# A change to a kernel

A Trainium2 kernel in raw Bass. Each change is traced through the code before it is run; then its result is given, and at the end why.

## The inputs

From the reference program:

~~~python
D_MODEL = 1024
BATCH = 1
SEQ = 128
DEPTH = 2
DEC_BATCH = 1
DEC_SEQ = 1024
PAST_LEN = 128
GRID_W = 64
HEAD_DIM = 64
D_POOL = D_MODEL // 4
D_ATTN = D_MODEL // 2
D_DELTA = D_MODEL // 4
D_MIX = D_POOL + D_ATTN + D_DELTA
POOL_WINDOWS = (2, 4, 8, 16)
N_POOL_GROUPS = 4
POOL_GROUP_DIM = D_POOL // N_POOL_GROUPS
N_Q_HEADS = D_ATTN // HEAD_DIM
N_KV_HEADS = 2
Q_PER_KV = N_Q_HEADS // N_KV_HEADS
D_KV = N_KV_HEADS * HEAD_DIM
N_DELTA_HEADS = D_DELTA // HEAD_DIM
CONV_K = 4
CHUNK = 64
Q_BLOCK = 128
ROPE_THETA = 10000.0
EPS = 1e-6
IN_WIDTHS = (D_POOL, D_POOL, D_ATTN, D_KV, D_KV, D_ATTN, 3 * D_DELTA, 2 * N_DELTA_HEADS, 2 * N_DELTA_HEADS, D_DELTA)
D_IN = sum(IN_WIDTHS)
kernel_name = "hybrid_pool_gqa_deltanet_diffusion_step"
~~~

The reference program's inputs, by name, type and shape:

~~~text
x_prompt: float32 [1, 128, 1024]
x_sample: float32 [1, 1024, 1024]
cache_attn_k: float32 [1, 2, 128, 2, 64]
cache_attn_v: float32 [1, 2, 128, 2, 64]
state_delta: float32 [1, 2, 2, 4, 64, 64]
c: float32 [1, 1024]
c_ctx: float32 [1024]
w_mod: float32 [2, 1024, 3072]
b_mod: float32 [2, 3072]
norm_pre: float32 [2, 1024]
norm_post: float32 [2, 1024]
w_in: float32 [2, 1024, 2832]
w_out: float32 [2, 1024, 1024]
pool_w: float32 [2, 4, 64, 64]
pool_scale: float32 [2, 256]
q_norm: float32 [2, 64]
k_norm: float32 [2, 64]
conv_w: float32 [2, 4, 768]
a_log: float32 [2, 2, 4]
dt_bias: float32 [2, 2, 4]
o_norm: float32 [2, 64]
~~~

## The kernel

This version passes the check below. Parts that the changes do not touch are left out, as marked.

~~~python
from contextlib import ExitStack
import math
import concourse.bass as bass
from concourse import mybir
F32 = mybir.dt.float32
F32R = mybir.dt.float32r
ALU = mybir.AluOpType
ACT = mybir.ActivationFunctionType
AX_X = mybir.AxisListType.X
AX_XY = mybir.AxisListType.XY
P = 128
DEPTH = 2
# ... lines 13 to 128 left out
def enter(nc, io, m, l, ctx, v, before=None):
# ... lines 130 to 173 left out
    ps, h_hi, z, zc, zu = m["ps"], v["h_hi"], m["z"], m["zc"], m["zu"]
# ... lines 175 to 247 left out
    def x_turn(pe, t):
# ... lines 249 to 251 left out
        for k in range(KD):
            last = nc.tensor.transpose(x_banks(t)[:, k, :], xn_tile(t)[:, P * k:P * k + P], m["ident"])
# ... lines 254 to 432 left out
    def vector(dve, last_half=None):
# ... lines 434 to 518 left out
        def mod_columns(part, bank):
            return (ps[:, bank, 2 * KD * part:2 * KD * part + 2 * KD].rearrange("p (j c) -> p j c", c=2),
# ... lines 521 to 621 left out
    def tensor(pe):
# ... lines 623 to 636 left out
        def mod_turn(n, bank):
            pe.wait_ge(mod_copied, n + 1)
            col = 8 * n if n < 4 else 8 * (n % 2)
            for j in range(4):
                last = nc.tensor.matmul(ps[:, bank, col + 2 * j:col + 2 * j + 2], mrow[n][:, P * j:P * j + P],
                                        m["masks"][:, M_SEL, 0:2], start=True, stop=True)
            last.then_inc(mod_turned, 1)
        def extra(n):
# ... lines 645 to 664 left out
            elif n == decay0 + 2:
                pe.wait_ge(decay_dve, 2)
                nc.tensor.transpose(ps[0:NT * 8, 6, 0:P], gc_mix[:].rearrange("p t x -> p (t x)"),
                                    m["ident"]).then_inc(rows_mm, 1)
            elif turn0 <= n < turn0 + NT:
# ... lines 670 to 676 left out
                for b in range(6):
                    last = nc.tensor.transpose(ps[:, 6 + b // 4, P * (b % 4):P * (b % 4) + P], conv_tile(t, b), m["ident"])
# ... lines 679 to 854 left out
POOL_BANKS = (0, 1, 2, 3, 6, 7)
# ... lines 856 to 868 left out
def mix_and_project(nc, io, m, l, more):
    with ExitStack() as ctx:
# ... lines 871 to 879 left out
        S = both("S", [P, S_CTX + 1, 2, HD])
# ... lines 881 to 894 left out
        ps, local, of = m["ps"], m["local"], m["of"]
# ... lines 896 to 942 left out
        def heads(bank, off=0):
            return ps[:, bank, off:off + 4 * CHUNK].rearrange("p (h e) -> p h e", e=CHUNK)
# ... lines 945 to 952 left out
        with nc.Block() as block:
# ... lines 954 to 997 left out
                    nc.gpsimd.tensor_tensor(split(kdb), k, by(m["ekd"]), ALU.mult)
                    nc.gpsimd.tensor_tensor(split(qg), q, by(m["eg"]), ALU.mult).then_inc(scaled, 1)
                def diagonal(j, d):
                    if j >= 2:
                        pool.wait_ge(p_out[d], j - 1)
                    nc.gpsimd.tensor_tensor(
                        diag[d][:, j % 2], local[:, L_ID, :].unsqueeze(1).unsqueeze(1).broadcast_to([P, 2, 2, CHUNK]),
                        m["egl"][:, :, turn_tile(j), d, :].unsqueeze(3).broadcast_to([P, 2, 2, CHUNK]),
                        ALU.mult).then_inc(diag_done, 1)
                def mask_level(j, i):
                    for d in range(2):
                        if j >= 1:
                            pool.wait_ge(x_mm[d], 5 * (j - 1) + i)
                        nc.gpsimd.tensor_tensor(by_pair(later(flat(ML[d][:, i - 1]), i, d)),
                                                later_pairs(EA[d][:, j % 3, :, 0].rearrange("p a n i -> p a (n i)"), i, d),
                                                level_mask(i, d), ALU.mult).then_inc(ml_done, 1)
                def first_level(j):
                    for d in range(2):
                        pool.wait_ge(ea_out, 2 * j + d + 1)
                        if j >= 2:
                            pool.wait_ge(uw_mm[d], j - 1)
                        nc.gpsimd.tensor_tensor(pairs(TR[d][:, j % 2, 1]), EA[d][:, j % 3, :, 0], first_mask(d), ALU.mult)
                    pool.drain()
                    for d in range(2):
                        r0 = TR[d][:, j % 2, 1]
                        nc.gpsimd.tensor_tensor(r0, local[:, L_ID, :].unsqueeze(1).broadcast_to([P, 4, CHUNK]), r0,
                                                ALU.subtract).then_inc(r0_done, 1)
                first_level(0)
                mask_level(0, 1)
                pool.wait_ge(pool_mm, 6)
                for j in range(STEPS):
                    mask_level(j, 2)
                    scale_tokens(j, 0)
                    mask_level(j, 3)
                    scale_tokens(j, 1)
                    mask_level(j, 4)
                    for d in range(2):
                        diagonal(j, d)
                    if j + 1 < STEPS:
                        first_level(j + 1)
                        mask_level(j + 1, 1)
                attn["gpsimd"](pool)
                out["gpsimd"](pool, nxt)
                if nxt:
                    nxt["gpsimd"](pool)
            @block.tensor
            def _(pe):
                def block_products(bank, i, lhs, rhs):
                    for h in range(NDH):
                        for c in range(2):
                            for b in range(2):
                                r, n = half_rows(c, b), HALF * h + HALF // 2 * b
                                out = by_block(ps[r, bank, n:n + HALF // 2], i)
                                last = nc.tensor.matmul(out, lhs(r, h, slice(HALF * b, HALF * b + HALF)),
                                                        rhs(r, h, b), start=True, stop=True)
                    return last
                def last_level(bank, to, lhs, rhs):
                    for h in range(NDH):
                        for c in range(2):
                            last = nc.tensor.matmul(ps[half_rows(c, to), bank, 4 * HALF + HALF * h:5 * HALF + HALF * h],
                                                    lhs(half_rows(c, 1 - to), h), rhs(half_rows(c, 1 - to), h), start=True, stop=True)
                    return last
                def gqp_products(j, d):
                    jj = j % 2
                    U, W = UW[d][:, 0], UW[d][:, 1]
                    tiles = [(c, par) for par in range(2) for c in range(2)]
                    def out(c, par, x, n):
                        return ps[rows(par), 6 + c, P * x + CHUNK * n:P * x + CHUNK * n + CHUNK]
                    for n in range(2):
                        for c, par in tiles:
                            r, h = rows(c), 2 * n + par
                            nc.tensor.matmul(beside(out(c, par, 0, n), out(c, par, 2, n)), W[r, h, :],
                                             beside(EA[d][r, j % 3, par, 1, n, :], kdb[d][r, jj, h, :]), start=True, stop=True,
                                             skip_group_check=True)
                        for c, par in tiles:
                            r, h = rows(c), 2 * n + par
                            nc.tensor.matmul(out(c, par, 0, n), qg[d][r, jj, h, :], local[r, L_ID, :], start=False, stop=True,
                                             skip_group_check=True)
                        for c, par in tiles:
                            r, h = rows(c), 2 * n + par
# ... lines 1078 to 1085 stand in the diff
                        for i in range(4):
                            last = nc.tensor.transpose(ps[:, 4, P * i:P * i + P], token_blocks(t, 2 * (1 - i // 2) + i % 2), m["ident"])
                        last.then_inc(kq_mm, 1)
                    elif name == "gram":
                        pe.wait_ge(kq_out, j + 1)
                        for n in range(2):
                            for c in range(2):
                                for par in range(2):
                                    tk = slice(CHUNK * c, CHUNK * c + CHUNK)
                                    last = nc.tensor.matmul(
                                        ps[rows(c), 4 + par, 0:2 * P].rearrange("p (x y) -> p x y", x=2)[:, :, CHUNK * n:CHUNK * n + CHUNK],
                                        KQ[rows(par), jj, n, tk], KQ[rows(par), jj, n::2, tk], start=True, stop=True,
                                        skip_group_check=True)
                        last.then_inc(gram_mm, 1)
                    elif name[0] == "x":
                        i = int(name[1])
                        for d in range(2):
                            if i == 1:
                                pe.wait_ge(t0_out, 2 * j + d + 1)
                                if j == 0:
                                    pe.wait_ge(y_zeroed, 1)
                            else:
                                pe.wait_ge(y_out[d], 5 * j + i - 1)
                            cut = slice(HALF * d, HALF * d + HALF)
                            if i < 5:
                                pe.wait_ge(ml_done, 2 * (4 * j + i - 1) + d + 1)
                                last = block_products(d, i, lambda r, h, cols: ML[d][r, i - 1, h, cols],
                                                      lambda r, h, b: earlier(TR[d][r, jj, 0, h, HALF * b:HALF * b + HALF], i, d))
                            else:
                                last = last_level(d, 1 - d, lambda r, h: EA[d][r, j % 3, h // 2, 0, h % 2, HALF * (1 - d):HALF * (2 - d)],
                                                  lambda r, h: TR[d][r, jj, 0, h, cut])
                            last.then_inc(x_mm[d], 1)
                    elif name[0] == "y":
                        i = int(name[1])
                        for d in range(2):
                            pe.wait_ge(x_out[d], 5 * j + i)
                            if i >= 2:
                                pe.wait_ge(r_out[d], 4 * j + i - 1)
                            elif j >= 1:
                                pe.wait_ge(y_out[d], 5 * j)
                            if i < 5:
                                last = block_products(2 + d, i, lambda r, h, cols: TR[d][r, jj, 1, h, cols],
                                                      lambda r, h, b: by_block(X[d][r, h, HALF // 2 * b:HALF // 2 * b + HALF // 2], i))
                            else:
                                last = last_level(2 + d, d, lambda r, h: X[d][r, h, :],
                                                  lambda r, h: TR[d][r, jj, 1, h, HALF * (1 - d):HALF * (2 - d)])
                            last.then_inc(y_mm[d], 1)
                    elif name in ("uw0", "uw1"):
                        d = int(name[2])
                        pe.wait_ge(y_out[d], 5 * j + 5)
                        pe.wait_ge(scaled, 2 * j + d + 1)
                        if j >= 1:
                            if d == 0:
                                pe.wait_ge(au_out, j)
                            else:
                                pe.wait_ge(p_out[1], j)
                        def factor(r, h):
                            return TR[d][r, jj, 1, place(h), :]
                        for h in range(NDH):
                            for c in range(2):
                                r = rows(c)
                                v = token_blocks(t, 4 + h // 2)[r, HD * (h % 2):HD * (h % 2) + HD]
                                last = nc.tensor.matmul(ps[r, 6 + d, :].rearrange("p (x h e) -> p x h e", x=2, h=4)[:, :, h, :],
                                                        factor(r, h), beside(v, kgn[d][r, jj, h, :]), start=True, stop=True)
                        last.then_inc(uw_mm[d], 1)
                    elif name in ("gpq0", "gpq1"):
                        d = int(name[3])
                        if d == 0:
                            pe.wait_ge(uw_out[0], j + 1)
                            pe.wait_ge(uw_out[1], j + 1)
                        else:
                            pe.wait_ge(p_out[0], j + 1)
                        gqp_products(j, d).then_inc(gqp_mm[d], 1)
                    elif name == "au":
                        pe.wait_ge(p_out[1], j + 1)
                        for h in range(NDH):
                            for d in range(2):
                                for c in range(2):
                                    r = rows(c)
                                    last = nc.tensor.matmul(heads(6)[r, h, :], EA[d][r, j % 3, h % 2, 1, h // 2, :], UW[d][r, 0, h, :],
# ... lines 1166 to 1168 left out
                for n in range(2 * (T // GRP)):
# ... lines 1170 to 1172 left out
                    bank = POOL_BANKS[n]
                    lat = min(GRP, N_LAT - GRP * g)
                    last = nc.tensor.matmul(ps[:, bank, 0:lat], m["poolw"][:, b, :], zu[:, b, UPAD + GRP * g:UPAD + GRP * g + lat],
                                            start=True, stop=True)
                    if lat < GRP:
                        last = nc.tensor.matmul(ps[:, bank, lat:GRP], m["poolw"][:, b, :], zu[:, b, 2 * UPAD + N_LAT:2 * UPAD + T],
# ... lines 1179 to 1224 left out
            def _(act):
# ... lines 1226 to 1264 left out
                nc.scalar.activation(warm[:], m["ident"][:, 0:1], ACT.Exp)
# ... lines 1266 to 1389 left out
def attention(nc, io, m, l, ctx, memory, au_out, o_out, state_out_done):
# ... lines 1391 to 1410 left out
    ps, z, br, of = m["ps"], m["z"], m["br"], m["of"]
# ... lines 1412 to 1640 left out
    def query_turn(pe, p, i):
# ... lines 1642 to 1644 left out
        for blk in range(4):
            last = nc.tensor.transpose(ps[:, 7, P * blk:P * blk + P], qhh[:, n % 4, blk, :], m["ident"])
        last.then_inc(turned, 1)
    def key_turn(pe, j):
# ... lines 1649 to 1651 left out
        for g in range(NKV):
            for i in range(2):
                c = 256 * g + P * i
                last = nc.tensor.transpose(ps[:, K_BANKS[j], c:c + P], khl[:, 2 * j + i, g, :], m["ident"])
# ... lines 1656 to 1661 left out
    def tensor(pe, out, nxt):
        def work(item):
            if item[0] == "hi":
                query_turn(pe, *item[1:])
            elif item[0] == "lo":
# ... lines 1667 to 1670 left out
                for blk in range(4):
                    last = nc.tensor.transpose(ps[0:HD + 1, 7, P * blk:P * blk + P], ql[:, n % 4, blk, 0:HD + 1], m["ident"])
                last.then_inc(turned, 1)
            elif item[0] == "max":
                _, p, i, blk = item
                n, g = call_number[p, i, blk], i if p == 0 else PAIRS[p][1]
                bank = call_bank(n)
# ... lines 1678 to 1682 left out
                if p == 0:
                    for h in range(Q_PER_KV):
                        last = nc.tensor.matmul(ps[:, bank, P * h:P * h + P], QH[:, 0, g, P * h:P * h + P],
                                                KH[:, g, LAT_KEYS:N_KEYS], start=True, stop=True)
                else:
                    col = 256 * i + P * (blk % 2)
                    for c in range(3):
                        last = nc.tensor.matmul(ps[:, bank + c, 0:GRP], QH[:, p % 3, blk // 2, col:col + P],
# ... lines 1691 to 1710 left out
            elif item[0] == "o":
# ... lines 1712 to 1714 left out
                for b in range(2):
                    last = nc.tensor.transpose(ps[:, 7, P * b:P * b + P], of[:, t, P * b:P * b + P], m["ident"])
# ... lines 1717 to 1756 left out
    def vector(dve, out, nxt):
        def maximum(p, i, blk):
            n, a = call_number[p, i, blk], ASKS.index((p, i))
            bank = call_bank(n)
# ... lines 1761 to 1763 left out
            if p == 0:
                nc.vector.tensor_reduce(ql[:, a % 4, :, HD], ps[:, bank, :].rearrange("p (h c) -> p h c", c=P), AX_X,
                                        ALU.max).then_inc(mx_read, 1)
            else:
                nc.vector.tensor_reduce(ql[:, a % 4, blk, HD:HD + 1], ps[:, bank:bank + 3, 0:GRP], AX_XY,
# ... lines 1769 to 1857 left out
def project_out(nc, io, m, l, ctx, attn, more):
# ... lines 1859 to 1887 left out
    ps, br = m["ps"], m["br"]
# ... lines 1889 to 2052 left out
    def spread_rows(pe, q):
# ... lines 2054 to 2056 left out
        for b in range(2):
            col = 256 * (q % 2) + P * b
            last = nc.tensor.matmul(ps[:, 3, col:col + P], m["gcol"][:, l, 2 * i + b, c:c + 1].broadcast_to([P, P]), m["ident"],
# ... lines 2060 to 2099 left out
def build(nc, io):
    with ExitStack() as ctx:
# ... lines 2102 to 2105 left out
        m["ident"] = masks[:, M_ID, :]
        m["mhalf"] = sb("mhalf", [P, 96])
        m["ps"] = ctx.enter_context(nc.psum_tensor("ps", [P, 8, 512], F32))
# ... lines 2109 to 2234 left out
~~~

## The check

Each version is built for the chip and then run in the instruction-level simulator with its race detector on. The run must end, and the outputs must be finite and agree with the reference within bounds. A version can fail by a data race, a semaphore race, a deadlock, NaN or inf, wrong values, a read of memory that it has not written, or a refusal by the build. The simulator fills memory that was never written with NaN and refuses most reads of bytes that still belong to an earlier tile.

## Change 1, to the kernel above

~~~diff
--- before.py
+++ after.py
@@ -1078,8 +1078,12 @@
                             last = nc.tensor.matmul(out(c, par, 1, n), kdb[d][r, jj, h, :], U[r, h, :], start=True, stop=True,
                                                     skip_group_check=True)
                     return last
+                def keep_busy():
+                    nc.tensor.matmul(ps[:, 0, 256:384], m["ident"], m["ident"], start=True, stop=True)
                 def phase(j, name):
                     t, jj = turn_tile(j), j % 2
+                    if name[0] in "xy":
+                        keep_busy()
                     if name == "kq":
                         if j >= 1:
                             pe.wait_ge(ea_out, 2 * j)
~~~

### Trace

1. The diff has one place, inside the tensor-engine block.
   - It adds `keep_busy()`, one matmul with both operands `m["ident"]`. It writes `ps[:, 0, 256:384]` with start and stop True, with no semaphore wait and no increment.
   - `phase(j, name)` now calls it first when `name[0] in "xy"`, that is for x1..x5 and y1..y5 of every step. No semaphore, shape or SBUF buffer changes.

2. Is the operand pair legal? `m["ident"]` is `masks[:, M_ID, :]`, in SBUF, and already serves as moving operand in the transposes and in `spread_rows`. Stationary 128 by 128 and moving 128 by 128 give 128 fp32 columns on 128 partitions. Columns 256 to 383 are bytes 1024 to 1535 of bank 0, so one bank holds them. The identity is loaded long before this block, since earlier transposes read it. Nothing here gives the build a reason to refuse.

3. Do the written columns meet live values of the x products? `block_products(d, i, ...)` for d = 0 writes bank 0 at `n = HALF * h + HALF // 2 * b`. With CHUNK 64 and HALF 32 (half a chunk, as `HALF * b` slices show), the largest n is 96 + 16 = 112, ending at 128. `last_level` writes from `4 * HALF` = 128 to `5 * HALF + 96` = 256. So x results occupy columns 0 to 255, and the new write starts at 256. These bytes are disjoint.

4. Does start=True spoil an open accumulation? It clears the written bits of the whole bank on all four quadrants. Every x product has `start=True, stop=True`, so none of them adds to an earlier partial sum. A later start overwrites whatever the bits say. Values of the x levels therefore survive.

5. Who else uses bank 0 at the time? Take step j = 0, level i = 2.
   - Phase "x2", d = 0: the waits are `y_out[0]` >= 1 and `ml_done` >= 3, then products go into bank 0 and `last.then_inc(x_mm[0], 1)` brings x_mm[0] to 2. Then d = 1 goes into bank 1.
   - The evacuation of bank 0 starts on x_mm[0] = 2 and reports through x_out[0]. Its lines are left out, but TensorE cannot read PSUM and GPSIMD has no PSUM access, so the reader is VectorE or ScalarE.
   - Phase "y2": formerly the first act was `pe.wait_ge(x_out[d], 5 * j + i)`, that is x_out[0] >= 2. The new matmul now stands in front of that wait.
   The queue thus has: x2 products in bank 0, x2 products in bank 1, the new write to bank 0, then the wait for the reader of bank 0.

6. Could an earlier wait order that write behind the reader? Within x2 the d = 1 half waits on `y_out[1]` and `ml_done`, neither of which depends on the evacuation of x2 in bank 0. Of the other printed phases, none waits on x_out. The phase order is not shown, but an interposed gram, kq or uw phase waits on kq_out, ea_out, y_out, scaled, au_out or p_out, not on x_out for this level. Nothing printed closes the question for i = 2; a middle trip such as j = 1, i = 3 (x_out[0] >= 8) and the last level i = 5 have the same form.

7. Are disjoint columns enough? The Trainium skill's PSUM page says a TensorE write and a VectorE or ScalarE access to one bank and quadrant at once raise a collision even at disjoint columns, and that guarding must go by bank and quadrant. The new write covers all four quadrants, so it shares them with the reader of the x products.

8. And the call before x phases? Before x(i+1), phase y(i) has waited for `x_out[0]` >= 5j + i, so the bank 0 reader of that level has finished. That side is ordered for i >= 2. Before x1 of j = 0, `POOL_BANKS` begins with bank 0, filled by the pooling matmuls up to GRP columns. Their reader may still be active, and there the same bytes could be overwritten; the deciding waits are left out, so that place stays open.

9. Weighing: no deadlock arises, as the matmul waits on nothing; no semaphore changes; nothing reads the identity product as a value in the x/y chain. The firm fault is the unordered TensorE write into bank 0 ahead of the x_out wait in each y phase, against the engine draining bank 0. A possible overwrite of pooling results ranks behind it. The forecast is a race report for a PSUM bank conflict.

Verdict before the run: it fails with a data race (chance of passing: 7 in 100).

### Result

The version failed with a data race.

~~~text
PsumBankConflict: PSUM bank conflict (core 0): PE WRITE(ps) and the earlier Activation READ(ps) both use PSUM bank 0, partitions 0-31, and nothing orders them: the earlier instruction is Activation instruction #188 and engine PE is only synchronized with Activation instructions through #187.
Prior Instruction I-12659 : ACT Activation wait:S[delta0_x_mm0]>=1 out=[dt.float32@delta_X0_0_set:[[128, 128], [1, 128]]] in=[dt.float32@ps_set:[[4096, 128], [1, 128]], 0, 1, 0] func=ActivationFunctionType.Copy  update:S[delta0_x_out0]++1
Current Instruction I-4539 :  PE Matmult out=[dt.float32@ps_set+256:[[4096, 128], [1, 128]]] in=[dt.float32@masks_set:[[768, 128], [1, 128]], dt.float32@masks_set:[[768, 128], [1, 128]]] start_tensor_calc=True stop_tensor_calc=True tile_size=(128, 128) tile_position=(0, 0) 
~~~

## Trying a fix

Steps 5 to 7 found this fault. The message shows it already at level 1 of step 0: Activation #188 waits on `delta0_x_mm0` >= 1, reads bank 0 and raises `delta0_x_out0`, while PE, synchronized only through #187, issues the `ps_set+256` write ahead of y1's `x_out[0]` wait.

~~~diff
--- before.py
+++ after.py
@@ -1083,6 +1083,4 @@
                 def phase(j, name):
                     t, jj = turn_tile(j), j % 2
-                    if name[0] in "xy":
-                        keep_busy()
                     if name == "kq":
                         if j >= 1:
@@ -1112,4 +1110,6 @@
                                 pe.wait_ge(y_out[d], 5 * j + i - 1)
                             cut = slice(HALF * d, HALF * d + HALF)
+                            if d == 0:
+                                keep_busy()
                             if i < 5:
                                 pe.wait_ge(ml_done, 2 * (4 * j + i - 1) + d + 1)
@@ -1124,4 +1124,6 @@
                         for d in range(2):
                             pe.wait_ge(x_out[d], 5 * j + i)
+                            if d == 0:
+                                keep_busy()
                             if i >= 2:
                                 pe.wait_ge(r_out[d], 4 * j + i - 1)
~~~

Each y call now follows the `x_out[0]` wait for its own level, so Activation's bank 0 read is ordered before the write. Each x call follows `t0_out` and `y_zeroed`, or `y_out[0]`, which also narrows step 8's doubt about pooling. Every phase keeps one extra matmul and no semaphore count changes. The risks are a left-out second reader of bank 0 that `x_out[0]` does not cover, and a full-array write beside small tiles. Both look unlikely. Chance of passing: 87 in 100.

The patched version passed the check.

The run confirms that the `y` call after `x_out[0]` leaves no reported conflict; the patched version was not run on a chip. This cures the fault, but the call no longer fills the wait for `x_out[0]`. The move in the `x` phases was never tested alone, so its need is unproven. The lines that drain bank 0 are left out, so that `x_out[0]` covers every reader there rests on the message and on the passing run.

## Why change 1 failed

The columns are disjoint, but by the skill's PSUM page the unit is bank × quadrant, so a chip can be harmed too: accesses that overlap in time raise `PSUM_COLLISION`, and readers mostly get wrong data.

In the passing kernel `pe.wait_ge(x_out[d], 5 * j + i)` stood before any TensorE work of the y phase, and for levels 1 to 4 the next x products into bank 0 waited for `y_out[0]` of that level, so they came only after the d = 0 products of that phase. What follows level 5 depends on the phase order, which is left out.

The trace in hindsight. The forecast was right, and steps 5 to 7 decided it. The run reports the same pattern at `y1` of step 0, one level before the traced `y2`; it also shows that the reader is ScalarE, which step 5 left open. Step 8's doubt about pooling results in bank 0 rested on left-out waits. The message of the failing run names no such pair, and the patched version passed with the x1 call of step 0 kept in bank 0, behind `t0_out` and `y_zeroed`. It does not show whether the earlier place of that call was safe.

To carry over. When a dummy matmul is added to keep TensorE busy, find every ScalarE or VectorE access, read or write, to the PSUM bank and quadrants that it writes, and check that each is ordered before or after it; free columns in the bank are not enough.
